# A change to a kernel

A Trainium2 kernel in Tile for eight cores. Each change is traced through the code before it is run; then its result is given, and at the end why.

## The inputs

From the reference program:

~~~python
D_MODEL = 1024
BATCH = 1
SEQ = 512
DEPTH = 1
ML_HEADS = 4
ML_HEAD_DIM = 128
ML_WIDTH = ML_HEADS * ML_HEAD_DIM
ML_CHUNK = 64
CONV_WIDTH = 4
AT_HEADS = 8
AT_HEAD_DIM = 64
AT_WIDTH = AT_HEADS * AT_HEAD_DIM
MIX_WIDTH = ML_WIDTH + AT_WIDTH
MOBA_BLOCK = 256
MOBA_TOPK = 3
MOBA_QCHUNK = 64
EPS = 1e-6
PROJ_SIZES = (2 * ML_WIDTH, ML_WIDTH, ML_WIDTH, ML_WIDTH, ML_HEADS, ML_HEADS, AT_WIDTH, AT_WIDTH, AT_WIDTH, AT_WIDTH)
PROJ_WIDTH = 4 * ML_WIDTH + ML_WIDTH + 2 * ML_HEADS + 4 * AT_WIDTH
kernel_name = 'hybrid_mlstm_moba_alibi'
_drawn_inputs = setup_float32
def setup_float32(seed: int = 0) -> dict:
    key = jax.random.key(0)
    ks = jax.random.split(key, 12)
    f32 = jnp.float32
    x = jax.random.normal(ks[0], (BATCH, SEQ, D_MODEL), f32)
    norm_w = 1.0 + 0.05 * jax.random.normal(ks[1], (DEPTH, D_MODEL), f32)
    w_in = jax.random.normal(ks[2], (DEPTH, D_MODEL, PROJ_WIDTH), f32) * D_MODEL ** -0.5
    b_igate = 0.1 * jax.random.normal(ks[3], (DEPTH, ML_HEADS), f32)
    b_fgate = jnp.linspace(3.0, 6.0, ML_HEADS, dtype=f32)[None, :] + 0.1 * jax.random.normal(ks[4], (DEPTH, ML_HEADS), f32)
    conv_w = jax.random.normal(ks[5], (DEPTH, CONV_WIDTH, 2 * ML_WIDTH), f32) * CONV_WIDTH ** -0.5
    conv_b = 0.02 * jax.random.normal(ks[6], (DEPTH, 2 * ML_WIDTH), f32)
    mlstm_norm_w = 1.0 + 0.05 * jax.random.normal(ks[7], (DEPTH, ML_WIDTH), f32)
    q_norm_w = 1.0 + 0.05 * jax.random.normal(ks[8], (DEPTH, AT_HEAD_DIM), f32)
    k_norm_w = 1.0 + 0.05 * jax.random.normal(ks[9], (DEPTH, AT_HEAD_DIM), f32)
    w_out = jax.random.normal(ks[10], (DEPTH, MIX_WIDTH, D_MODEL), f32) * MIX_WIDTH ** -0.5
    return {'x': x, 'norm_w': norm_w, 'w_in': w_in, 'b_igate': b_igate, 'b_fgate': b_fgate,
            'conv_w': conv_w, 'conv_b': conv_b, 'mlstm_norm_w': mlstm_norm_w,
            'q_norm_w': q_norm_w, 'k_norm_w': k_norm_w, 'w_out': w_out}
def setup_float32(seed=0):
    import zlib
    import numpy as np
    out = dict(_drawn_inputs(seed))
    spreads = {}
    factors = {'b_igate': 200.0, 'conv_b': 7.187, 'mlstm_norm_w': 3.007, 'q_norm_w': 8.0, 'k_norm_w': 8.0}
    for name, (base, spread) in spreads.items():
        noise = np.random.default_rng([zlib.crc32(name.encode()), seed]).standard_normal(out[name].shape)
        drawn = base * np.exp(spread * noise) if base else spread * noise
        out[name] = __import__('jax').numpy.asarray(drawn.astype(out[name].dtype))
    for name, factor in factors.items():
        out[name] = (out[name] * factor).astype(out[name].dtype)
    return out
def setup_inputs():
    return {k: jnp.asarray(v).astype(jnp.bfloat16) for k, v in setup_float32(0).items()}
~~~

## The kernel

This version passes the check below.

~~~python
import concourse.bass as bass
from concourse import mybir
from concourse.replica_groups import get_cc_xor_peer_info
BF = mybir.dt.bfloat16
F32 = mybir.dt.float32
OP = mybir.AluOpType
AF = mybir.ActivationFunctionType
ET = mybir.EngineType
NEG = -1e30
EPS = 1e-6
LNEXP = "natural_log_exp_and_others"
EXPTANH = "exp_and_others"
def input_shard_spec():
    return {}
def _bc(col, n):
    return col.unsqueeze(2).broadcast_to([128, col.shape[1], n])
class _Arm:
    def __init__(self, tc, sb, ps, C, ins, pid):
        self.tc, self.nc, self.sb, self.psp, self.C, self.ins, self.pid = tc, tc.nc, sb, ps, C, ins, pid
    def ps(self, shape, dt, name):
        return self.psp.tile(shape, dt, name=name, tag="b", bufs=6)
    def t(self, shape, dt, name):
        return self.sb.tile(shape, dt, name=name)
    def warm(self, n, w=512):
        for _ in range(n):
            self.nc.tensor.matmul(self.C["pw"][:, 0:w], self.C["ones"][:], self.C["wz"][:, 0:w], start=True, stop=True)
    def cols(self, rows, n, name):
        nc = self.nc
        pv = self.ps([128, n], BF, "p" + name)
        nc.tensor.transpose(pv[:], rows[0:n, :], self.C["ident"][0:n, 0:n])
        c = self.t([128, n], F32, name)
        nc.vector.tensor_copy(c[:], pv[:])
        return c
    def front(self):
        nc, C, xt = self.nc, self.C, self.C["xt"]
        xT = self.xT = self.t([128, 8, 512], BF, "xT")
        ss = self.ss = self.t([128, 4], F32, "ss")
        ja = self.t([128, 1024], BF, "ja")
        jd = self.t([128, 1024], BF, "jd")
        self.warm(5)
        nw = self.cols(C["rows"], 8, "nwc")
        def square(i, eng):
            if eng == 0:
                nc.scalar.activation(ja[:], xt[:, i, :], AF.Square, accum_out=ss[:, i:i + 1])
            else:
                nc.vector.tensor_tensor_reduce(jd[:], xt[:, i, :], xt[:, i, :], 1.0, 0.0, OP.mult, OP.add, ss[:, i:i + 1])
        square(0, 0)
        square(1, 1)
        for hf in range(2):
            pts = [self.ps([128, 4, 256], BF, f"pt{hf}{b}") for b in range(2)]
            for u in range(2):
                for k in range(8):
                    nc.tensor.transpose(pts[k % 2][:, k // 2, u * 128:(u + 1) * 128], xt[:, 2 * hf + u, k * 128:(k + 1) * 128], C["ident"][:])
            for k in range(8):
                dst, src = xT[:, k, hf * 256:(hf + 1) * 256], pts[k % 2][:, k // 2, :]
                if k % 2 == 0:
                    nc.scalar.mul(dst, src, nw[:, k:k + 1])
                else:
                    nc.vector.tensor_scalar_mul(dst, src, nw[:, k:k + 1])
        self.warm(6)
        square(2, 0)
        square(3, 1)
        L = self.t([128, 4], F32, "L")
        rs = self.rs = self.t([128, 4], F32, "rs")
        nc.scalar.activation(L[:], ss[:], AF.Ln, bias=C["eps"][:], scale=1.0 / 1024)
        nc.scalar.activation(rs[:], L[:], AF.Exp, scale=-0.5)
    def halve(self):
        hrs = self.t([128, 4], F32, "hrs")
        self.nc.gpsimd.tensor_scalar_mul(hrs[:], self.rs[:], 0.5)
        return hrs
    def arm(self, sb, pid):
        self.sb, self.pid = sb, pid
        return self
    def proj_cm(self, w, name, mid=None, at=1):
        p = self.ps([128, 512], F32, name)
        for k in range(8):
            self.nc.tensor.matmul(p[:], w[:, k, :], self.xT[:, k, :], start=(k == 0), stop=(k == 7))
            if mid and k == at:
                mid()
        return p
    def proj_tm(self, w, i, n, name):
        p = self.ps([128, n], F32, name)
        for k in range(8):
            self.nc.tensor.matmul(p[:], self.xT[:, k, i * 128:(i + 1) * 128], w[:, k, :], start=(k == 0), stop=(k == 7))
        return p
    def finish(self, y, i, scale, eng):
        nc = self.nc
        pt = self.ps([128, 128], BF, "pty")
        nc.tensor.transpose(pt[:], y, self.C["ident"][:])
        dst = self.C["send"][:, i // 2, i % 2, :, :]
        src = pt[:].unsqueeze(1).broadcast_to([128, 4, 128])
        if eng == 0:
            nc.scalar.mul(dst, src, scale)
        else:
            nc.vector.tensor_scalar_mul(dst, src, scale)
def _mlstm(A, load_wout):
    tc, nc, C, ins, pid = A.tc, A.nc, A.C, A.ins, A.pid
    w_in = ins["w_in"]
    def sect(off):
        return w_in[0, :, bass.ds(pid * 128 + off, 128)].rearrange("(k p) c -> p k c", p=128)
    wv = A.t([128, 8, 136], BF, "wv")
    wq = A.t([128, 8, 128], BF, "wq")
    wk = A.t([128, 8, 128], BF, "wk")
    woz = A.t([128, 8, 256], BF, "woz")
    cb = A.t([1, 2, 128], BF, "cb")
    gb = A.t([128, 8], BF, "gb")
    rows = A.t([16, 128], BF, "rowsm")
    nc.sync.dma_start(out=wv[:, :, 128:136], in_=w_in[0, :, 2560:2568].rearrange("(k p) c -> p k c", p=128))
    nc.sync.dma_start(out=wv[:, :, 0:128], in_=sect(1024))
    nc.sync.dma_start(out=gb[:, 0:4], in_=ins["b_igate"][0:1, :].broadcast_to([128, 4]))
    nc.sync.dma_start(out=gb[:, 4:8], in_=ins["b_fgate"][0:1, :].broadcast_to([128, 4]))
    nc.sync.dma_start(out=rows[0:4, :], in_=ins["conv_w"][0, :, bass.ds(pid * 128, 128)])
    nc.sync.dma_start(out=rows[4:8, :], in_=ins["conv_w"][0, :, bass.ds(pid * 128 + 512, 128)])
    nc.sync.dma_start(out=wq[:], in_=sect(0))
    nc.sync.dma_start(out=rows[8:9, :], in_=ins["mlstm_norm_w"][0:1, bass.ds(pid * 128, 128)])
    nc.sync.dma_start(out=cb[:], in_=ins["conv_b"][0:1, :].rearrange("o (h c) -> o h c", h=2)[:, :, bass.ds(pid * 128, 128)])
    nc.sync.dma_start(out=wk[:], in_=sect(512))
    nc.sync.dma_start(out=woz[:, :, 0:128], in_=sect(1536))
    nc.sync.dma_start(out=woz[:, :, 128:256], in_=sect(2048))
    load_wout(0, pid)
    ident, ones, identF, onesF, trilF, zer = (C[n] for n in ("ident", "ones", "identF", "onesF", "trilF", "zer"))
    idb = identF[:].unsqueeze(1).broadcast_to([128, 4, 128])
    vb = A.t([128, 4, 129], BF, "vb")
    nc.gpsimd.memset(vb[:, :, 128:129], 1.0)
    xps = [A.t([128, 516], BF, f"xp{n}") for n in range(2)]
    for n in range(2):
        nc.gpsimd.memset(xps[n][:, 0:4], 0.0)
    rs = A.rs
    hrs = A.halve()
    wq4 = A.t([128, 1], F32, "wq4")
    dg = A.t([128, 8, 128], BF, "dg")
    g = A.t([128, 2, 4], F32, "g")
    gbd = gb[:].rearrange("p (a b) -> p a b", a=2)[:, :, bass.ds(pid, 1)].rearrange("p a b -> p (a b)")
    for i in range(4):
        pv = A.proj_tm(wv, i, 136, "pvt")
        if i == 0:
            dgR = A.t([128, 4, 128], F32, "dgR")
            nc.vector.tensor_mul(dgR[:], idb, _bc(rs[:], 128))
        gd = pv[:, 128:136].rearrange("p (a b) -> p a b", a=2)[:, :, bass.ds(pid, 1)].rearrange("p a b -> p (a b)")
        nc.vector.scalar_tensor_tensor(g[:, :, i], gd, rs[:, i:i + 1], gbd, OP.mult, OP.add)
        nc.scalar.mul(vb[:, i, 0:128], pv[:, 0:128], rs[:, i:i + 1])
        if i == 3:
            cols = A.cols(rows, 9, "mc")
            for n in range(8):
                nc.gpsimd.tensor_scalar_mul(dg[:, n, :], ident[:], cols[:, n:n + 1])
            nc.gpsimd.tensor_scalar_mul(wq4[:], cols[:, 8:9], 0.25)
    gi, gf = g[:, 0, :], g[:, 1, :]
    nf = A.t([128, 4], F32, "nf")
    nc.vector.scalar_tensor_tensor(nf[:], gf, -1.0, gf, OP.mult, OP.max)
    nc.scalar.activation(nf[:], nf[:], AF.Exp, scale=-1.0)
    nc.scalar.activation(nf[:], nf[:], AF.Ln, bias=1.0)
    lf = A.t([128, 4], F32, "lf")
    nc.vector.scalar_tensor_tensor(lf[:], gf, 0.0, nf[:], OP.min, OP.subtract)
    lc = A.t([128, 4], F32, "lc")
    nc.vector.tensor_tensor_scan(lc[:], lf[:], zer[:, 0:4], 0.0, OP.add, OP.add)
    pR = A.ps([128, 512], F32, "pR")
    nc.tensor.matmul(pR[:], onesF[:], dgR[:].rearrange("p a b -> p (a b)"), start=True, stop=True)
    rsb = A.t([128, 512], F32, "rsb")
    nc.scalar.copy(rsb[:], pR[:])
    nc.scalar.preload_act_table_set(EXPTANH)
    bc = A.t([128, 4], F32, "bc")
    ac = A.t([128, 4], F32, "ac")
    dgA = A.t([128, 4, 128], F32, "dgA")
    def cumsum():
        pb = A.ps([128, 4], F32, "pb")
        nc.tensor.matmul(pb[:], trilF[:], lf[:], start=True, stop=False)
        nc.tensor.matmul(pb[:], onesF[:], lc[:], start=False, stop=True)
        nc.vector.tensor_copy(bc[:], pb[:])
        nc.vector.tensor_sub(ac[:], gi, bc[:])
        nc.vector.tensor_mul(dgA[:], idb, _bc(ac[:], 128))
    pq = A.proj_cm(wq, "pq", mid=cumsum)
    nc.vector.tensor_mul(xps[0][:, 4:516], pq[:], rsb[:])
    pA = A.ps([128, 512], F32, "pA")
    nc.tensor.matmul(pA[:], onesF[:], dgA[:].rearrange("p a b -> p (a b)"), start=True, stop=True)
    M = A.t([128, 512], F32, "M")
    nc.vector.tensor_tensor_scan(M[:], pA[:], zer[:], 0.0, OP.max, OP.max)
    pk = A.proj_cm(wk, "pk")
    W = [A.t([128, 512 - 128 * j], F32, f"W{j}") for j in range(4)]
    def weights(j):
        nc.scalar.activation(W[j][:], M[:, 128 * j:512], AF.Exp, bias=ac[:, j:j + 1], scale=-1.0)
        nc.gpsimd.affine_select(W[j][:, 0:128], W[j][:, 0:128], pattern=[[1, 128]], compare_op=OP.is_ge, fill=0.0, base=0, channel_multiplier=-1)
    def conv(n):
        pc = A.ps([128, 512], F32, f"pc{n}")
        nc.tensor.matmul(pc[:], cb[:, n, :], C["orow"][:], start=True, stop=False)
        for t in range(4):
            nc.tensor.matmul(pc[:], dg[:, 4 * n + t, :], xps[n][:, 1 + t:513 + t], start=False, stop=(t == 3))
        e = A.t([128, 512], F32, f"e{n}")
        nc.scalar.activation(e[:], pc[:], AF.Tanh, scale=0.5)
        s = A.t([128, 512], BF, f"s{n}")
        nc.vector.scalar_tensor_tensor(s[:], e[:], 1.0, pc[:], OP.add, OP.mult)
        return s
    weights(0)
    nc.vector.tensor_mul(xps[1][:, 4:516], pk[:], rsb[:])
    E = A.t([128, 4], F32, "E")
    mj = A.t([128, 128], F32, "mj")
    for i in range(4):
        nc.vector.tensor_tensor_reduce(mj[:], M[:, i * 128:(i + 1) * 128], identF[:], 1.0, 0.0, OP.mult, OP.add, E[:, i:i + 1])
    nc.vector.tensor_add(E[:], E[:], bc[:])
    qT = conv(0)
    nc.scalar.activation(E[:], E[:], AF.Exp, scale=-1.0)
    nc.gpsimd.tensor_scalar_min(E[:], E[:], 1e18)
    th = A.t([128, 4, 256], F32, "th")
    zs = A.t([128, 4, 128], F32, "zs")
    hs = A.t([128, 4, 128], F32, "hs")
    def gates(i):
        p = A.proj_tm(woz, i, 256, "poz")
        nc.scalar.activation(th[:, i, :], p[:], AF.Tanh, scale=hrs[:, i:i + 1])
        nc.vector.scalar_tensor_tensor(zs[:, i, :], th[:, i, 128:256], 1.0, p[:, 128:256], OP.add, OP.mult)
        nc.gpsimd.tensor_scalar_mul(zs[:, i, :], zs[:, i, :], rs[:, i:i + 1])
    gates(0)
    weights(1)
    kT = conv(1)
    gates(1)
    weights(2)
    gates(2)
    gates(3)
    nc.scalar.preload_act_table_set(LNEXP)
    weights(3)
    P, pS = [], []
    def score(j):
        n = 512 - 128 * j
        p = A.ps([128, 512], F32, f"pS{j}")
        nc.tensor.matmul(p[:, 0:n], kT[:, 128 * j:128 * j + 128], qT[:, 128 * j:512], start=True, stop=True)
        pS.append(p)
        P.append(A.t([128, n], BF, f"P{j}"))
    def decay(j, a, b):
        nc.vector.scalar_tensor_tensor(P[j][:, a:b], pS[j][:, a:b], 0.25 * 128 ** -0.5, W[j][:, a:b], OP.mult, OP.mult)
    pns = []
    def context(h):
        pn = A.ps([128, 2, 129], F32, f"pn{h}")
        for i in range(2 * h, 2 * h + 2):
            for j in range(i + 1):
                nc.tensor.matmul(pn[:, i % 2, :], P[j][:, 128 * (i - j):128 * (i - j) + 128], vb[:, j, :], start=(j == 0), stop=(j == i))
        pns.append(pn)
    def head(h):
        d = A.t([128, 2], F32, f"dn{h}")
        s = A.t([128, 2], F32, f"s2{h}")
        r = A.t([128, 2], F32, f"r{h}")
        sl = slice(2 * h, 2 * h + 2)
        den = pns[h][:, :, 128:129].rearrange("p a b -> p (a b)")
        nc.vector.scalar_tensor_tensor(hs[:, sl, :], th[:, sl, 0:128], 1.0, pns[h][:, :, 0:128], OP.add, OP.mult)
        nc.vector.scalar_tensor_tensor(d[:], den, -1.0, E[:, sl], OP.mult, OP.max)
        nc.vector.tensor_max(d[:], d[:], den)
        nc.vector.scalar_tensor_tensor(d[:], d[:], EPS, d[:], OP.mult, OP.mult)
        for u in range(2):
            sq = A.t([128, 128], F32, f"sq{h}{u}")
            nc.scalar.activation(sq[:], hs[:, 2 * h + u, :], AF.Square, scale=512 ** -0.5, accum_out=s[:, u:u + 1])
        for u in range(2):
            nc.scalar.activation(r[:, u:u + 1], s[:, u:u + 1], AF.Ln, bias=d[:, u:u + 1])
        nc.scalar.activation(r[:], r[:], AF.Exp, scale=-0.5)
        return r
    def gated(h):
        sl = slice(2 * h, 2 * h + 2)
        nc.vector.tensor_mul(hs[:, sl, :], hs[:, sl, :], zs[:, sl, :])
    def out(h, r):
        for u in range(2):
            i = 2 * h + u
            y = A.t([128, 128], BF, f"y{i}")
            if u == 0:
                nc.vector.tensor_scalar_mul(y[:], hs[:, i, :], r[:, u:u + 1])
            else:
                nc.scalar.mul(y[:], hs[:, i, :], r[:, u:u + 1])
            A.finish(y[:], i, wq4[:], 1 - u)
    score(0)
    score(1)
    score(2)
    score(3)
    decay(0, 0, 256)
    decay(1, 0, 384)
    context(0)
    decay(0, 256, 512)
    decay(2, 0, 256)
    decay(3, 0, 128)
    context(1)
    A.warm(4)
    r0 = head(0)
    gated(0)
    out(0, r0)
    A.post(0)
    A.warm(4)
    r1 = head(1)
    gated(1)
    out(1, r1)
def _attn(A, load_wout):
    tc, nc, C, ins, pid = A.tc, A.nc, A.C, A.ins, A.pid
    w_in = ins["w_in"]
    def sect(off):
        return w_in[0, :, bass.ds(pid * 128 + (off - 512), 128)].rearrange("(k p) c -> p k c", p=128)
    wt = {n: A.t([128, 8, 128], BF, "aw" + n) for n in "qk"}
    wvz = A.t([128, 8, 256], BF, "awvz")
    rows = A.t([2, 128], BF, "rowsa")
    nc.sync.dma_start(out=wt["q"][:], in_=sect(2568))
    nc.sync.dma_start(out=wt["k"][:], in_=sect(3080))
    for u in range(2):
        nc.sync.dma_start(out=rows[0:1, u * 64:u * 64 + 64], in_=ins["q_norm_w"][0:1, :])
        nc.sync.dma_start(out=rows[1:2, u * 64:u * 64 + 64], in_=ins["k_norm_w"][0:1, :])
    nc.sync.dma_start(out=wvz[:, :, 0:128], in_=sect(3592))
    nc.sync.dma_start(out=wvz[:, :, 128:256], in_=sect(4104))
    load_wout(1, pid - 4)
    ident, ones = C["ident"], C["ones"]
    slope = A.t([128, 8], F32, "slope")
    for hd in range(8):
        nc.gpsimd.memset(slope[:, hd:hd + 1], 2.0 ** -(hd + 1))
    sl = slope[:, bass.ds(pid * 2 - 8, 2)]
    half = A.t([128, 2], F32, "half")
    nc.gpsimd.memset(half[:], 0.0)
    nc.gpsimd.memset(half[0:64, 0:1], 1.0)
    nc.gpsimd.memset(half[64:128, 1:2], 1.0)
    blk = A.t([128, 128], BF, "blk")
    nc.gpsimd.memset(blk[:], 0.0)
    nc.gpsimd.memset(blk[0:64, 0:64], 1.0 / 64)
    nc.gpsimd.memset(blk[64:128, 64:128], 1.0 / 64)
    va = A.t([128, 4, 2, 65], BF, "va")
    nc.gpsimd.memset(va[:, :, :, 64:65], 1.0)
    kr = A.t([128, 512], F32, "kr")
    nc.gpsimd.iota(kr[:], pattern=[[1, 512]], base=0, channel_multiplier=0, allow_small_or_imprecise_dtypes=True)
    kc = A.t([128, 4], F32, "kc")
    nc.gpsimd.iota(kc[:], pattern=[[128, 4]], base=0, channel_multiplier=1, allow_small_or_imprecise_dtypes=True)
    sls = A.t([128, 2], F32, "sls")
    nc.gpsimd.tensor_copy(sls[:], sl)
    al, bk = [], []
    for hd in range(2):
        a = A.t([128, 512], F32, f"al{hd}")
        nc.gpsimd.tensor_scalar_mul(a[:], kr[:], sls[:, hd:hd + 1])
        al.append(a)
        b = A.t([128, 4], F32, f"bk{hd}")
        nc.gpsimd.tensor_scalar_mul(b[:], kc[:], sls[:, hd:hd + 1])
        bk.append(b)
    rs = A.rs
    hrs = A.halve()
    em = A.t([128, 4], F32, "em")
    nc.vector.tensor_scalar(em[:], A.ss[:], EPS / 1024, EPS * EPS, OP.mult, OP.add)
    dE = A.t([128, 4, 128], BF, "dE")
    for i in range(4):
        nc.vector.tensor_scalar_mul(dE[:, i, :], ident[:], em[:, i:i + 1])
    qz = A.t([128, 2, 512], BF, "qz")
    kT = A.t([128, 512], BF, "kTa")
    zs = []
    def square(n, p):
        s = A.t([128, 512], BF, "sq" + n)
        nc.scalar.activation(s[:], p[:], AF.Square)
        return s
    def rnorm(n, s):
        pss = A.ps([128, 512], F32, "pss" + n)
        nc.tensor.matmul(pss[:], ones[:], dE[:].rearrange("p a b -> p (a b)"), start=True, stop=False)
        nc.tensor.matmul(pss[:], blk[:], s[:], start=False, stop=True)
        r = A.t([128, 512], F32, "r" + n)
        nc.scalar.activation(r[:], pss[:], AF.Ln)
        nc.scalar.activation(r[:], r[:], AF.Exp, scale=-0.5)
        return r
    def value(i):
        p = A.proj_tm(wvz, i, 256, "apv")
        nc.vector.tensor_scalar_mul(va[:, i, :, 0:64], p[:, 0:128].rearrange("p (a b) -> p a b", a=2), rs[:, i:i + 1])
        t = A.t([128, 128], F32, f"ath{i}")
        z = A.t([128, 128], F32, f"azs{i}")
        def gate():
            nc.scalar.activation(t[:], p[:, 128:256], AF.Tanh, scale=hrs[:, i:i + 1])
            nc.vector.scalar_tensor_tensor(z[:], t[:], 1.0, p[:, 128:256], OP.add, OP.mult)
            nc.gpsimd.tensor_scalar_mul(z[:], z[:], hrs[:, i:i + 1])
        zs.append(z)
        return gate
    pq = A.proj_cm(wt["q"], "apq")
    sq = square("q", pq)
    cols = A.cols(rows, 2, "ac2")
    wc = A.t([128, 1], F32, "wc")
    nc.gpsimd.tensor_scalar(wc[:], cols[:, 0:1], cols[:, 1:2], 0.125, OP.mult, OP.mult)
    nc.gpsimd.tensor_scalar_mul(half[:], half[:], wc[:])
    pk = A.proj_cm(wt["k"], "apk")
    sk = square("k", pk)
    mx = A.t([128, 2, 4], F32, "mx")
    dm = A.t([128, 2, 4, 128], BF, "dm")
    junk2 = A.t([128, 512], BF, "junk2")
    Ps = {}
    def rowmax(hd, i):
        n = 128 * (i + 1)
        pS = A.ps([128, 512], F32, "pSa")
        nc.tensor.matmul(pS[:, 0:n], qz[:, hd, 128 * i:n], kT[:, 0:n], start=True, stop=False)
        nc.tensor.matmul(pS[:, n - 128:n], ident[:], C["maskQ"][:], start=False, stop=True)
        nc.vector.tensor_tensor_reduce(junk2[:, 0:n], pS[:, 0:n], al[hd][:, 0:n], 1.0, -3e38, OP.add, OP.max, mx[:, hd, i:i + 1])
    def diag(hd):
        for i in range(4):
            nc.vector.tensor_scalar(dm[:, hd, i, :], ident[:], mx[:, hd, i:i + 1], -1.0, OP.mult, OP.mult)
    rq = rnorm("q", sq)
    g0 = value(0)
    for hd in range(2):
        nc.vector.scalar_tensor_tensor(qz[:, hd, :], pq[:], half[:, hd:hd + 1], rq[:], OP.mult, OP.mult)
    rk = rnorm("k", sk)
    nc.vector.tensor_mul(kT[:], pk[:], rk[:])
    nc.scalar.preload_act_table_set(EXPTANH)
    g1 = value(1)
    g0()
    rowmax(0, 0)
    rowmax(0, 1)
    g1()
    rowmax(0, 2)
    rowmax(0, 3)
    diag(0)
    value(2)()
    rowmax(1, 0)
    rowmax(1, 1)
    rowmax(1, 2)
    rowmax(1, 3)
    diag(1)
    def probs(hd, j):
        n = 512 - 128 * j
        pT = A.ps([128, 512], F32, "pTa")
        nc.tensor.matmul(pT[:, 0:n], kT[:, 128 * j:128 * j + 128], qz[:, hd, 128 * j:512], start=True, stop=False)
        nc.tensor.matmul(pT[:, 0:128], ident[:], C["maskT"][:], start=False, stop=False)
        nc.tensor.matmul(pT[:, 0:n], ones[:], dm[:, hd, j:4, :].rearrange("p a b -> p (a b)"), start=False, stop=True)
        pe = A.t([128, n], BF, f"pe{hd}{j}")
        nc.scalar.activation(pe[:], pT[:, 0:n], AF.Exp, bias=bk[hd][:, j:j + 1])
        Ps[hd, j] = pe
    def context(i):
        po = A.ps([128, 2, 65], F32, "apo")
        for hd in range(2):
            for j in range(i + 1):
                nc.tensor.matmul(po[:, hd, :], Ps[hd, j][:, 128 * (i - j):128 * (i - j) + 128], va[:, j, hd, :], start=(j == 0), stop=(j == i))
        rc = A.t([128, 2], F32, f"rc{i}")
        nc.vector.reciprocal(rc[:], po[:, :, 64:65].rearrange("p a b -> p (a b)"))
        y = A.t([128, 128], BF, f"ay{i}")
        for hd in range(2):
            nc.vector.scalar_tensor_tensor(y[:, hd * 64:hd * 64 + 64], po[:, hd, 0:64], rc[:, hd:hd + 1], zs[i][:, hd * 64:hd * 64 + 64], OP.mult, OP.mult)
        return y
    def leave(i, y):
        A.finish(y[:], i, 1.0, 1)
    probs(0, 0)
    probs(0, 1)
    value(3)()
    probs(1, 0)
    probs(1, 1)
    probs(0, 2)
    y0 = context(0)
    probs(0, 3)
    y1 = context(1)
    leave(0, y0)
    probs(1, 2)
    leave(1, y1)
    A.post(0)
    probs(1, 3)
    y2 = context(2)
    y3 = context(3)
    leave(2, y2)
    leave(3, y3)
    A.warm(6)
def kernel(tc, ins, outs):
    nc = tc.nc
    x, out = ins["x"], outs[0]
    grp = [list(range(8))]
    engines = {ET.PE, ET.Activation, ET.DVE, ET.Pool}
    with tc.sbuf_pool(name="main", bufs=1) as pool, tc.psum_pool(name="pf", bufs=1) as pfp, tc.psum_pool(name="pm", bufs=1) as pm:
        C = {}
        xt = C["xt"] = pool.tile([128, 4, 1024], BF, name="xt")
        for i in range(4):
            nc.sync.dma_start(out=xt[:, i, :], in_=x[0, i * 128:(i + 1) * 128, :])
        rows = C["rows"] = pool.tile([8, 128], BF, name="rows")
        nc.scalar.dma_start(out=rows[:], in_=ins["norm_w"][0, :].rearrange("(r c) -> r c", c=128))
        nc.scalar.preload_act_table_set(LNEXP)
        pid = nc.partition_id()
        send = C["send"] = pool.tile([128, 2, 2, 4, 128], BF, name="send")
        recv = pool.tile([128, 2, 8, 128], BF, name="recv")
        res = pool.tile([128, 2, 256], BF, name="res")
        full = pool.tile([128, 2, 2, 4, 256], BF, name="full")
        xres = pool.tile([128, 2, 256], BF, name="xres")
        wout = pool.tile([128, 8, 256], BF, name="wout")
        pf = [pfp.tile([128, 512], F32, name=f"pf{u}") for u in range(2)]
        C["pw"] = pf[1]
        def const(name, shape, dt):
            C[name] = pool.tile(shape, dt, name=name)
            return C[name]
        ones = const("ones", [128, 128], BF)
        nc.vector.memset(ones[:], 1.0)
        wz = const("wz", [128, 512], BF)
        nc.vector.memset(wz[:], 0.0)
        onesF = const("onesF", [128, 128], F32)
        nc.vector.memset(onesF[:], 1.0)
        identF = const("identF", [128, 128], F32)
        nc.gpsimd.affine_select(identF[:], onesF[:], pattern=[[1, 128]], compare_op=OP.is_equal, fill=0.0, base=0, channel_multiplier=-1)
        zer = const("zer", [128, 512], F32)
        nc.vector.memset(zer[:], 0.0)
        eps = const("eps", [128, 1], F32)
        nc.vector.memset(eps[:], EPS)
        ident = const("ident", [128, 128], BF)
        nc.vector.tensor_copy(ident[:], identF[:])
        orow = const("orow", [1, 512], BF)
        nc.vector.memset(orow[:], 1.0)
        trilF = const("trilF", [128, 128], F32)
        nc.gpsimd.affine_select(trilF[:], zer[:, 0:128], pattern=[[1, 128]], compare_op=OP.is_ge, fill=-1.0, base=0, channel_multiplier=-1)
        maskT = const("maskT", [128, 128], BF)
        nc.gpsimd.affine_select(maskT[:], zer[:, 0:128], pattern=[[1, 128]], compare_op=OP.is_ge, fill=NEG, base=0, channel_multiplier=-1)
        maskQ = const("maskQ", [128, 128], BF)
        nc.gpsimd.affine_select(maskQ[:], zer[:, 0:128], pattern=[[-1, 128]], compare_op=OP.is_ge, fill=NEG, base=0, channel_multiplier=1)
        def load_wout(t, q):
            nc.sync.dma_start(out=wout[:], in_=ins["w_out"][0, :, bass.ds(q * 256, 256)].rearrange("(r p) c -> p r c", p=128))
            xv = xt[:].rearrange("p (h t) c -> t p h c", t=2)
            nc.gpsimd.tensor_copy(xres[:], xv[t][:, :, bass.ds(q * 256, 256)])
        with tc.collective(replica_groups=grp, shared_outs=[recv[:, 0], recv[:, 1], full[:]], sems=4) as cc:
            s_y, s_o = cc.sems[0:2], cc.sems[2:4]
            def post(h):
                return cc.remote_dma_broadcast_einops(recv[:, h], send[:, h].rearrange("p t q c -> p (t q) c"), remote_sem=s_y[h], rearrange="R p S c -> S p R c")
            with tc.manual_schedule(engines=engines):
                A = _Arm(tc, pool, pm, C, ins, pid)
                A.post = post
                A.front()
            with tc.If(pid < 4) as cmp:
                with tc.sbuf_pool(name="sm", bufs=1) as sb:
                    with tc.manual_schedule(engines=engines):
                        _mlstm(A.arm(sb, nc.s_assert_within(pid, 0, 3)), load_wout)
            with cmp.Else():
                with tc.sbuf_pool(name="sa", bufs=1) as sb:
                    with tc.manual_schedule(engines=engines):
                        _attn(A.arm(sb, nc.s_assert_within(pid, 4, 7)), load_wout)
            inc = post(1)
            with tc.manual_schedule(engines=engines):
                for h in range(2):
                    nc.tensor.matmul(pf[h][:, 0:256], ident[:], xres[:, h, :], start=True, stop=False)
                    cc.wait_inc(s_y[h], inc, acquire=[recv[:, h]])
                    for r in range(8):
                        nc.tensor.matmul(pf[h][:, 0:256], recv[:, h, r, :], wout[:, r, :], start=False, stop=(r == 7))
                    if h == 0:
                        nc.vector.tensor_copy(res[:, h, :], pf[h][:, 0:256])
                    else:
                        nc.scalar.copy(res[:, h, :], pf[h][:, 0:256])
                    for arm in tc.SwitchCoreId([ET.Pool], n=128):
                        rank = arm.logical % 8
                        to = get_cc_xor_peer_info(arm.logical, rank)
                        mask, n = 0, 0
                        for b in range(16):
                            if to.peer_dma_mask >> b & 1 and n < 8:
                                mask, n = mask | 1 << b, n + 1
                        assert n == 8
                        cc.remote_dma(full[:, h, rank // 4, rank % 4, :], res[:, h, :], remote_sem=s_o[h], pid=to.peer_pid, routing_id=to.peer_routing_id, dma_engine_mask=mask)
            ov = out[0, :, :].rearrange("(h t p) c -> h p t c", p=128, h=2)
            with tc.If(pid == 0):
                for h in range(2):
                    cc.wait_inc(s_o[h], 64, acquire=[full[:, h]])
                    nc.sync.dma_start(out=ov[h], in_=full[:, h].rearrange("p t q c -> p t (q c)"))
~~~

## The check

Each version is built for the chip and then run in the instruction-level simulator with its race detector on. The run must end, and the outputs must be finite and agree with the reference within bounds. A version can fail by a data race, a semaphore race, a deadlock, NaN or inf, wrong values, a read of memory that it has not written, or a refusal by the build. The simulator fills memory that was never written with NaN and refuses most reads of bytes that still belong to an earlier tile. Tile gives a tile its slot at its first write; tiles of one tag take their slots in the order in which the code first writes them, while other ready work may be reordered; a deadlock over slots is found when the kernel is built.

## Change 1, to the kernel above

~~~diff
--- before.py
+++ after.py
@@ -207,15 +207,6 @@
         nc.scalar.activation(th[:, i, :], p[:], AF.Tanh, scale=hrs[:, i:i + 1])
         nc.vector.scalar_tensor_tensor(zs[:, i, :], th[:, i, 128:256], 1.0, p[:, 128:256], OP.add, OP.mult)
         nc.gpsimd.tensor_scalar_mul(zs[:, i, :], zs[:, i, :], rs[:, i:i + 1])
-    gates(0)
-    weights(1)
-    kT = conv(1)
-    gates(1)
-    weights(2)
-    gates(2)
-    gates(3)
-    nc.scalar.preload_act_table_set(LNEXP)
-    weights(3)
     P, pS = [], []
     def score(j):
         n = 512 - 128 * j
@@ -234,14 +225,16 @@
         pns.append(pn)
     def head(h):
         d = A.t([128, 2], F32, f"dn{h}")
-        s = A.t([128, 2], F32, f"s2{h}")
-        r = A.t([128, 2], F32, f"r{h}")
         sl = slice(2 * h, 2 * h + 2)
         den = pns[h][:, :, 128:129].rearrange("p a b -> p (a b)")
         nc.vector.scalar_tensor_tensor(hs[:, sl, :], th[:, sl, 0:128], 1.0, pns[h][:, :, 0:128], OP.add, OP.mult)
         nc.vector.scalar_tensor_tensor(d[:], den, -1.0, E[:, sl], OP.mult, OP.max)
         nc.vector.tensor_max(d[:], d[:], den)
         nc.vector.scalar_tensor_tensor(d[:], d[:], EPS, d[:], OP.mult, OP.mult)
+        return d
+    def norm(h, d):
+        s = A.t([128, 2], F32, f"s2{h}")
+        r = A.t([128, 2], F32, f"r{h}")
         for u in range(2):
             sq = A.t([128, 128], F32, f"sq{h}{u}")
             nc.scalar.activation(sq[:], hs[:, 2 * h + u, :], AF.Square, scale=512 ** -0.5, accum_out=s[:, u:u + 1])
@@ -249,38 +242,58 @@
             nc.scalar.activation(r[:, u:u + 1], s[:, u:u + 1], AF.Ln, bias=d[:, u:u + 1])
         nc.scalar.activation(r[:], r[:], AF.Exp, scale=-0.5)
         return r
+    gz = A.t([128, 4, 128], F32, "gz")
     def gated(h):
         sl = slice(2 * h, 2 * h + 2)
-        nc.vector.tensor_mul(hs[:, sl, :], hs[:, sl, :], zs[:, sl, :])
-    def out(h, r):
+        nc.vector.tensor_mul(gz[:, sl, :], hs[:, sl, :], zs[:, sl, :])
+    def rows_out(h, r):
+        ys = []
         for u in range(2):
             i = 2 * h + u
             y = A.t([128, 128], BF, f"y{i}")
             if u == 0:
-                nc.vector.tensor_scalar_mul(y[:], hs[:, i, :], r[:, u:u + 1])
+                nc.vector.tensor_scalar_mul(y[:], gz[:, i, :], r[:, u:u + 1])
             else:
-                nc.scalar.mul(y[:], hs[:, i, :], r[:, u:u + 1])
-            A.finish(y[:], i, wq4[:], 1 - u)
+                nc.scalar.mul(y[:], gz[:, i, :], r[:, u:u + 1])
+            ys.append(y)
+        return ys
+    def leave(h, ys):
+        for u in range(2):
+            A.finish(ys[u][:], 2 * h + u, wq4[:], 1 - u)
+        A.post(h)
+    gates(0)
+    weights(1)
+    kT = conv(1)
+    gates(1)
+    weights(2)
+    gates(2)
+    weights(3)
+    A.first(0)
     score(0)
     score(1)
+    decay(0, 0, 256)
+    decay(1, 0, 384)
+    decay(0, 256, 512)
+    gates(3)
+    nc.scalar.preload_act_table_set(LNEXP)
     score(2)
     score(3)
-    decay(0, 0, 256)
-    decay(1, 0, 384)
-    context(0)
-    decay(0, 256, 512)
     decay(2, 0, 256)
     decay(3, 0, 128)
+    context(0)
     context(1)
     A.warm(4)
-    r0 = head(0)
+    d0 = head(0)
+    r0 = norm(0, d0)
     gated(0)
-    out(0, r0)
-    A.post(0)
+    d1 = head(1)
+    ys0 = rows_out(0, r0)
+    r1 = norm(1, d1)
+    gated(1)
+    leave(0, ys0)
+    ys1 = rows_out(1, r1)
     A.warm(4)
-    r1 = head(1)
-    gated(1)
-    out(1, r1)
+    leave(1, ys1)
 def _attn(A, load_wout):
     tc, nc, C, ins, pid = A.tc, A.nc, A.C, A.ins, A.pid
     w_in = ins["w_in"]
@@ -401,6 +414,7 @@
     rowmax(1, 2)
     rowmax(1, 3)
     diag(1)
+    A.first(1)
     def probs(hd, j):
         n = 512 - 128 * j
         pT = A.ps([128, 512], F32, "pTa")
@@ -441,6 +455,7 @@
     y3 = context(3)
     leave(2, y2)
     leave(3, y3)
+    A.post(1)
     A.warm(6)
 def kernel(tc, ins, outs):
     nc = tc.nc
@@ -493,13 +508,17 @@
             nc.sync.dma_start(out=wout[:], in_=ins["w_out"][0, :, bass.ds(q * 256, 256)].rearrange("(r p) c -> p r c", p=128))
             xv = xt[:].rearrange("p (h t) c -> t p h c", t=2)
             nc.gpsimd.tensor_copy(xres[:], xv[t][:, :, bass.ds(q * 256, 256)])
-        with tc.collective(replica_groups=grp, shared_outs=[recv[:, 0], recv[:, 1], full[:]], sems=4) as cc:
-            s_y, s_o = cc.sems[0:2], cc.sems[2:4]
+        probe = pool.tile([128, 2, 8, 8], BF, name="probe")
+        with tc.collective(replica_groups=grp, shared_outs=[recv[:, 0], recv[:, 1], full[:], probe[:]], sems=6) as cc:
+            s_y, s_o, s_p = cc.sems[0:2], cc.sems[2:4], cc.sems[4:6]
+            def first(n):
+                cc.remote_dma_broadcast_einops(probe[:, n], wz[:, 0:8], remote_sem=s_p[n], repeat="R p c -> S p R c")
             def post(h):
-                return cc.remote_dma_broadcast_einops(recv[:, h], send[:, h].rearrange("p t q c -> p (t q) c"), remote_sem=s_y[h], rearrange="R p S c -> S p R c")
+                inc = cc.remote_dma_broadcast_einops(recv[:, h], send[:, h].rearrange("p t q c -> p (t q) c"), remote_sem=s_y[h], rearrange="R p S c -> S p R c")
+                assert inc == 16
             with tc.manual_schedule(engines=engines):
                 A = _Arm(tc, pool, pm, C, ins, pid)
-                A.post = post
+                A.post, A.first = post, first
                 A.front()
             with tc.If(pid < 4) as cmp:
                 with tc.sbuf_pool(name="sm", bufs=1) as sb:
@@ -509,11 +528,10 @@
                 with tc.sbuf_pool(name="sa", bufs=1) as sb:
                     with tc.manual_schedule(engines=engines):
                         _attn(A.arm(sb, nc.s_assert_within(pid, 4, 7)), load_wout)
-            inc = post(1)
             with tc.manual_schedule(engines=engines):
                 for h in range(2):
                     nc.tensor.matmul(pf[h][:, 0:256], ident[:], xres[:, h, :], start=True, stop=False)
-                    cc.wait_inc(s_y[h], inc, acquire=[recv[:, h]])
+                    cc.wait_inc(s_y[h], 16, acquire=[recv[:, h]])
                     for r in range(8):
                         nc.tensor.matmul(pf[h][:, 0:256], recv[:, h, r, :], wout[:, r, :], start=False, stop=(r == 7))
                     if h == 0:
~~~

### Trace

1. Hunks in order.
   - The call block `gates(0)` … `weights(3)` leaves its old place.
   - `head` is split into `head` (returns `d`) and `norm` (tiles `s2{h}`, `r{h}`).
   - A new tile `gz` [128,4,128] fp32 receives the product that `gated` used to write into `hs`. `out` becomes `rows_out` and `leave`, and `leave` ends in `A.post(h)`.
   - The call block returns in a new order: `weights(3)` before the LNEXP preload, `A.first(0)` added, scores 0 and 1 with their decays before `gates(3)`, and `context(0)` after all decays.
   - `_attn` gains `A.first(1)` after `diag(1)` and `A.post(1)` after `leave(3, y3)`.
   - `kernel` gains `probe` [128,2,8,8] bf16, six semaphores instead of four, `s_p`, `first`, and an assertion in `post`. The shared `inc = post(1)` goes, and the wait uses 16.

2. Names. `A.post, A.first = post, first` runs before `A.front()`, and `arm` returns `self`, so both arms find `first`. `gz` is made before `gated` is called, and `hs`, `th`, `zs`, `E` and `wq4` precede the calls. `kT` is assigned by `conv(1)` before `score(0)` is called. No name is unbound.

3. Activation tables. ACT order is tanh of gates 0, exp of weights 1, tanh of conv 1, gates 1, weights 2, gates 2, weights 3, tanh of gates 3, then `preload_act_table_set(LNEXP)`. Does `weights(3)` need the set it used to follow? It uses Exp only. The Trainium skill's ScalarE page lists exp with tanh in `exp_and_others`, and exp with ln in the other set. The last Tanh precedes the preload; Ln and Exp in `norm` follow it. Closed.

4. Does every `W` and `P` byte exist before use? `weights(0)` is earlier, and 1 to 3 run before the scores. `decay(0, 0, 256)` and `decay(0, 256, 512)` together cover P0's 512 columns; `decay(1, 0, 384)` covers all 384 of P1, `decay(2, 0, 256)` all 256 of P2, and `decay(3, 0, 128)` all 128 of P3. `context(0)` reads P0 columns 0 to 255 and P1 columns 0 to 127. `context(1)` with i=2 reads P0 from 256, P1 from 128, P2 from 0; with i=3 it reads P0 from 384, P1 from 256, P2 from 128, P3 from 0. Every read falls inside a written range.

5. PSUM slots: tag "b" has 6 banks, and `pf0`, `pf1` take the other two. Walking the PE order: poz0, pc1, poz1, poz2, pS0, pS1, poz3, pS2, pS3, pn0, pn1, then four `pty`.
   - Six tiles before pS2 are pc1, poz1, poz2, pS0, pS1, poz3, so pS2 may need pc1's slot. Its last reader is the DVE op in `conv(1)`, which stands before the decays and depends only on earlier PE and ACT work.
   - pS3 may need poz1, and pn0 poz2; their readers are ACT and DVE ops of gates 1 and 2, already ahead.
   - pn1 may need pS0, last read by `decay(0, 256, 512)`. That DVE op needs only `score(0)` and W0, both ahead of it.
   - The first two `pty` tiles may need pS1 and poz3, whose readers precede.
   - The last two may need pS2 and pS3, freed by `decay(2, …)` and `decay(3, …)`.

   No PE write waits on something behind it.

6. Could DVE block PE the other way? DVE runs decays 0 and 1, then zs of `gates(3)`, which needs PE's poz3 and ACT's tanh. PE reaches poz3 straight after `score(1)`, without P. Then decays 2 and 3 need scores 2 and 3, also before any context. The Pool multiply of `zs[:, 3]` follows and is needed only by `gated(1)`. There is no cycle.

7. The tail. `head(0)` writes `hs[:, 0:2]` and d0; `norm(0, d0)` squares `hs` on ACT; `gated(0)` reads `hs` and writes `gz[:, 0:2]`. `head(1)` touches `hs[:, 2:4]` and pn1. `rows_out(0, r0)` reads `gz` and r0, which `norm` returned. For h=1 the same holds with slices 2:4. The old in-place write came after the squares read `hs`; now there is no overwrite at all. The arithmetic stays `hs*zs*r`. Tile tracks the read-after-write pairs between ACT and DVE.

   `ys[u]` for u=0 is made on DVE and finished on eng 1, which is DVE; for u=1 both are ACT. As before, `finish` for i=2,3 writes `send[:, 1]`, while `post(0)` reads `send[:, 0]`: disjoint ranges.

8. Posting. In both arms `post(0)` and `post(1)` are now each called once: mLSTM through `leave(0)` and `leave(1)`, attention through `A.post(0)` after `leave(1, y1)` and `A.post(1)` after `leave(3, y3)`. Both halves of `send[:, 1]` are written before the second. Each core therefore issues each post once, as before. The shared wait `cc.wait_inc(s_y[h], 16, acquire=[recv[:, h]])` has a sender on each path, and `post(0)` already crossed the If boundary this way.

   Does 16 equal the old `inc`? The code asserts it at build time, so a mismatch would be an assertion and not a hang. The printed counts fit: `s_o` takes 8 engines from each of 8 senders and waits for 64. A broadcast to 8 peers over 16 engines would use 2 engines per peer, and 8 senders give 16. The increment rule of the broadcast is not printed, so this is consistent, not proven.

9. The probe. Source `wz[:, 0:8]` is written by `nc.vector.memset(wz[:], 0.0)` before the collective opens. With `repeat="R p c -> S p R c"` the destination `probe[:, n]` is [128,8,8], which is p, R, c. Core R writes slot R. Cores 0 to 3 send n=0 (slots 0 to 3) and cores 4 to 7 send n=1 (slots 4 to 7). Two senders never share bytes, and no instruction reads `probe`, so the unfilled slots never enter a computation. `probe` lives in `main`, so nothing takes its bytes over while the kernel runs.

10. Is an unwaited semaphore a fault? `s_p[0]` and `s_p[1]` receive increments from four senders each, and no wait names them. No wait can be met by a wrong increment, and none can hang. The remaining question is what happens on leaving `tc.collective`: if it clears semaphores without ordering against late arrivals, a probe increment would be unordered with that clear. Core 2's last wait is on `s_y[1]`, which includes core 5's later post; the DMA page of the Trainium skill says two DMAs are not ordered by sharing a queue, so this wait does not prove the probe landed. The exit code is not printed, so this remains open and is not counted as a finding.

11. Space. The growth is 2048 bytes for `gz` and 256 for `probe` per partition. The large tiles printed sum to around 100 KiB of about 208 KiB. Small.

12. Weighing. The reorder has no cycle, no unwritten read and no changed arithmetic. The riskiest new access is the remote write into `probe`, which nothing waits for; it is held harmless by the disjoint R slots and by the absence of any reader or any wait on `s_p`. The literal 16 is guarded by `assert inc == 16`. The forecast is a pass, with a semaphore complaint over `s_p` as the main alternative.

Verdict before the run: it passes the check (chance of passing: 68 in 100).

### Result

The version failed with a semaphore race.

~~~text
concourse.bass_interp.WorkerRaceCondition: Worker process crashed during simulation: 3 (exit code 1), 4 (exit code 1), 5 (exit code 1), 6 (exit code 1), 7 (exit code 1), 8 (exit code 1)
Worker 3 raised bass_rust.SemaphoreRace: Pool (I-2108) clears semaphore 105:collective_4_88 from 8 to 0 but is not ordered after these increments of it, which may then land after it:
core 3 (I-467) (incremented it to 2)
core 0 (I-467) (incremented it to 4)
core 2 (I-467) (incremented it to 6)
core 1 (I-467) (incremented it to 8)
(The other workers' errors are in this exception's `raised`, and on stderr.)
~~~

## Trying a fix

Step 10 left this open. On worker 3, Pool (I-2108) clears semaphore 105 from 8 to 0, unordered after increments by cores 3, 0, 2 and 1 to 2, 4, 6 and 8. Only cores 0 to 3 call the added `A.first(0)`, and a `repeat=` push adds 2 per sender, so 105 is `s_p[0]`. No `cc.wait_inc` names it, and waits on `s_y` or `s_o` order none of those increments. `s_p[1]` has the same slip: cores 4 to 7 call `A.first(1)`, again 4 × 2 = 8. The other workers' errors are not printed. A repair must announce 8 on each semaphore, on every core. One loop after the join does so for both arms; announced counts are waited for at the kernel's end, even without a reader of `probe`.

~~~diff
--- before.py
+++ after.py
@@ -548,4 +548,6 @@
                         assert n == 8
                         cc.remote_dma(full[:, h, rank // 4, rank % 4, :], res[:, h, :], remote_sem=s_o[h], pid=to.peer_pid, routing_id=to.peer_routing_id, dma_engine_mask=mask)
+            for n in range(2):
+                cc.wait_inc(s_p[n], 8, acquire=[probe[:, n]])
             ov = out[0, :, :].rearrange("(h t p) c -> h p t c", p=128, h=2)
             with tc.If(pid == 0):
~~~

Both probe counts are then awaited before the kernel ends, which should order all eight senders' increments before the clears. Each core sends one probe without waiting for another's, so no cycle arises, and no space is added. `s_o`'s announced counts are already waited for at the end on cores other than 0. A wrong total would hang, but the message confirms 8 for one slot and symmetry gives the other. A hidden fault elsewhere in the reordered arms is the remaining risk. Chance of passing: 88 in 100.

The patched version passed the check.

The run confirms that announcing both counts cures the fault, though not each announcement alone; the patched version was not run on a chip. It gives up no part of the change; the kernel's end now also waits for the probes. "A repair must announce 8 on each semaphore" is too strict: both arms could send on one semaphore, announced as 16. "A wrong total would hang" holds only for a total above 8.

## Why change 1 failed

The deciding rule comes from the tools: the kernel's end waits for announced counts, and a remote increment that no wait covers stays unordered with the clear there, whether or not it has landed. Before the change each semaphore used by a remote send, in `s_y` and `s_o`, had its count announced by a `cc.wait_inc`.

On a chip nothing printed shows a wrong result, and no instruction reads `probe`.

The trace in hindsight. Step 10 reached the place and put it aside. It saw that `s_p[0]` and `s_p[1]` "receive increments from four senders each, and no wait names them", asked about a clear on leaving the collective, and then wrote that it "is not counted as a finding". Its own argument that core 5's later post does not prove the probe landed already showed that the wait on `s_y[1]` does not order it. The step also calls that wait core 2's last, which is false: the counts of `s_o` announced under `tc.If(pid == 0)` are carried to the other cores at the join and waited for at the end, though they do not cover `s_p` either.

Step 12 turned the fault into a reassurance by citing "the absence of any reader or any wait on `s_p`". Disjoint R slots protect the bytes and say nothing of the semaphore. Step 8's reckoning of 16 agrees with the 2 per sender in the message, and the patched version passed with `assert inc == 16` in place.

To carry over. When a change adds a remote send with its own `remote_sem`, look for a `cc.wait_inc` that announces the full count, senders times 2 for a `rearrange=` or `repeat=` broadcast as used here, even where no instruction reads the destination.
